# A change to a kernel

A Trainium2 kernel in Tile. Each change is traced through the code before it is run; then its result is given, and at the end why.

## The inputs

From the reference program:

~~~python
D_MODEL = 1024
BATCH = 1
SEQ = 512
DEPTH = 2
DEC_BATCH = 1
DEC_SEQ = 256
PAST_LEN = 128
N_MIXERS = 2
N_ATTN_LAYERS = (DEPTH + 1) // 2
N_CONV_LAYERS = DEPTH // 2
HEAD_DIM = 64
N_HEADS = D_MODEL // HEAD_DIM
N_KV_HEADS = N_HEADS // 4
Q_PER_KV = N_HEADS // N_KV_HEADS
WINDOW = 128
BLOCK = 128
N_BUCKETS = 32
MAX_DISTANCE = 128
CONV_WIDTH = 3
D_FF = 4 * D_MODEL
PLE_DIM = 256
EPS = 1e-6
NEG_INF = -1e30
kernel_name = "hybrid_swa_shortconv_encoder"
_drawn_inputs = setup_inputs
def setup_inputs(seed: int = 0) -> dict:
    key = jax.random.key(seed)
    ks = jax.random.split(key, 20)
    f32 = jnp.float32
    D = D_MODEL
    qkv_w = (N_HEADS + 2 * N_KV_HEADS) * HEAD_DIM
    def nrm(k, shape, scale):
        return jax.random.normal(k, shape, f32) * scale
    return {
        "x_prompt": nrm(ks[0], (BATCH, SEQ, D), 1.0),
        "x_sample": nrm(ks[1], (DEC_BATCH, DEC_SEQ, D), 1.0),
        "p_prompt": nrm(ks[2], (DEPTH, BATCH, SEQ, PLE_DIM), 1.0),
        "p_sample": nrm(ks[3], (DEPTH, DEC_BATCH, DEC_SEQ, PLE_DIM), 1.0),
        "rel_bias": nrm(ks[4], (N_BUCKETS, N_HEADS), 0.3),
        "attn_w_qkv": nrm(ks[5], (N_ATTN_LAYERS, D, qkv_w), D ** -0.5),
        "attn_w_o": nrm(ks[6], (N_ATTN_LAYERS, N_HEADS * HEAD_DIM, D), (N_HEADS * HEAD_DIM) ** -0.5),
        "attn_sink": nrm(ks[7], (N_ATTN_LAYERS, N_HEADS), 0.5),
        "conv_w_in": nrm(ks[8], (N_CONV_LAYERS, D, 3 * D), D ** -0.5),
        "conv_w": nrm(ks[9], (N_CONV_LAYERS, CONV_WIDTH, D), CONV_WIDTH ** -0.5),
        "conv_w_out": nrm(ks[10], (N_CONV_LAYERS, D, D), D ** -0.5),
        "mlp_w_up": nrm(ks[11], (DEPTH, D, D_FF), D ** -0.5),
        "mlp_w_down": nrm(ks[12], (DEPTH, D_FF, D), D_FF ** -0.5),
        "ple_w_gate": nrm(ks[13], (DEPTH, D, D), D ** -0.5),
        "ple_w_proj": nrm(ks[14], (DEPTH, PLE_DIM, D), PLE_DIM ** -0.5),
        "norm_mix": 1.0 + nrm(ks[15], (DEPTH, D), 0.05),
        "norm_mlp": 1.0 + nrm(ks[16], (DEPTH, D), 0.05),
        "norm_ple": 1.0 + nrm(ks[17], (DEPTH, D), 0.05),
        "final_norm": 1.0 + nrm(ks[18], (D,), 0.05),
    }
def setup_inputs(seed=0):
    import zlib
    import numpy as np
    out = dict(_drawn_inputs(seed))
    spreads = {}
    factors = {'attn_sink': 54.835, 'norm_ple': 6.243}
    for name, (base, spread) in spreads.items():
        noise = np.random.default_rng([zlib.crc32(name.encode()), seed]).standard_normal(out[name].shape)
        drawn = base * np.exp(spread * noise) if base else spread * noise
        out[name] = __import__('jax').numpy.asarray(drawn.astype(out[name].dtype))
    for name, factor in factors.items():
        out[name] = (out[name] * factor).astype(out[name].dtype)
    return out
~~~

## The kernel

This version passes the check below. Parts that the changes do not touch are left out, as marked.

~~~python
import itertools
from contextlib import ExitStack
import numpy as np
import concourse.bass as bass
import concourse.tile as tile
from concourse import mybir
from concourse._compat import with_exitstack
from concourse.masks import make_identity
F32 = mybir.dt.float32
F32R = mybir.dt.float32r
AF = mybir.ActivationFunctionType
ALU = mybir.AluOpType
PSUM = bass.MemoryType.PSUM
DRAM = bass.MemoryType.DRAM
P = 128
D = 1024
KB = D // P
SEQS = (512, 256)
T = sum(SEQS)
HEADS, KV, HD = 16, 4, 64
# ... lines 21 to 24 left out
CH = 1024
BM, BS, BO, BT, BL = 1, 3, 1, 2, 5
NA = 1
FG = 4
NG = FF // (FG * P)
H = T // 2
# ... lines 31 to 35 left out
def trunk_kernel(ctx: ExitStack, tc: tile.TileContext, a: dict, out: bass.AP):
# ... lines 37 to 40 left out
    slots = ctx.enter_context(tc.tile_pool(name="slots", bufs=1))
    wp = ctx.enter_context(tc.tile_pool(name="wp", bufs=2))
# ... lines 43 to 49 left out
    def tap(t, m):
        return vec[:, (7 + t) * KB + m : (7 + t) * KB + m + 1]
# ... lines 52 to 60 left out
    def split(hi, lo, src):
        first = act.activation(hi, src, AF.Copy)
        dve.tensor_tensor(lo, src, hi.bitcast(F32), ALU.subtract)
        return first.ins
    def fetch(src):
        raw = wp.tile([P, CH], F32, name="wraw", bufs=3)
        nc.sync.dma_start(raw[:, : src.shape[1]], src)
        return raw
    def weight(src, n, raw=None, tag="w"):
        m = CH if src is None else src.shape[1]
        if raw is None:
            raw = fetch(src)
        pool, bufs = (wp, 2) if tag == "w" else (more, 1)
        hi, lo = (pool.tile([P, CH], F32R, tag=f"{tag}{p}", name=f"{tag}{p}", bufs=bufs) for p in ("hi", "lo"))
        split(hi[:, :m], lo[:, :m], raw[:, :m])
        return blocks(hi[:, :m], n), blocks(lo[:, :m], n)
    BANKS = {"A": 4, "C": 2, "B": 2}
    def bank(tag, name):
        return psum.tile([P, 512], F32, tag=tag, name=name, bufs=BANKS[tag])
# ... lines 80 to 85 left out
    def both(name="mm", tag=None):
        return [t[:, :H] for t in fresh(name, 2, tag)]
    def pieces(ps):
        return [(t, H * i, H * i + H) for i, t in enumerate(ps)]
    def group2(ps, terms, first=True, last=True):
        n = len(terms)
        for i, (wh, wl, xh, xl) in enumerate(terms):
            for j, (w, x) in enumerate(((wh, xh), (wh, xl), (wl, xh))):
                for t, o, e in pieces(ps):
                    pe.matmul(t, lhsT=w, rhs=x[:, o:e], start=first and i == 0 and j == 0, stop=last and i == n - 1 and j == 2)
    def group(ps, terms, tokens=T):
# ... lines 97 to 108 left out
    more = None
    def slot(i, name, dt=F32R, n=T):
        return (slots if i < 32 else more).tile([P, n], dt, tag=f"S{i}", name=name)
    def big(name, dt=F32):
        nonlocal turn
        if more is None:
            return tmp.tile([P, T], dt, tag="t", name=name)
        turn += 1
        return tmp.tile([P, T], dt, tag=f"q{turn % 6}", name=name, bufs=1)
    def terms_of(w, xs, col=0):
        hi, lo = w
        c = slice(col, col + P)
        return [(wh[:, c], wl[:, c], xh, xl) for wh, wl, xh, xl in zip(hi, lo, *xs)]
# ... lines 122 to 124 left out
    class Norm:
        n = T
        def __init__(self, i, name, places, acc, rstd=None):
# ... lines 128 to 130 left out
        def block(self, m, xb):
            g = gain(self.i, m)
            hi, lo = (slot(self.places[8 * p + m], f"xs_{self.name}") for p in range(2))
            self.xs[0].append(hi[:])
            self.xs[1].append(lo[:])
            act.activation(hi[:], xb, AF.Copy, scale=g)
            dve.scalar_tensor_tensor(lo[:], xb, g, hi[:].bitcast(F32), ALU.mult, ALU.subtract)
            self.square(m, xb)
# ... lines 139 to 151 left out
        def acc_parts(self):
            ah, al = self.aside("ah", F32R), self.aside("al", F32R)
            self.last = split(ah, al, self.acc)
            return ah, al
        def table(self):
            if not self.ready:
                with tc.issue_after(self.last):
                    act.preload_act_table_set(EXP_LN)
            self.ready = True
        def sum_squares(self, psum, also=None, parts=None, tag=None):
            n = self.n
            ah, al = parts or self.acc_parts()
            terms = [(ones, ah), (ones, al)]
            if also is not None:
                sq = self.temp("sq")
                dve.tensor_tensor(sq, also, also, ALU.mult)
                terms.append((ones32, sq))
            if more is None:
                t = psum.tile([P, 1024], F32, tag="mm", name="ss")
                out = [(t[:, :512], 0, 512), (t[:, 512:n], 512, n)]
            else:
                out = pieces(both("ss", tag)) if n == T else [(fresh("ss")[:, :n], 0, n)]
            for t, o, e in out:
                for i, (w, z) in enumerate(terms):
                    pe.matmul(t, lhsT=w[:], rhs=z[:, o:e], start=i == 0, stop=i == len(terms) - 1)
            return out
        def rstd(self, psum, ss=None):
            for step in self.rstd_steps(psum, ss):
                step()
            return self.r
        def rstd_steps(self, psum, ss=None):
            n = self.n
            if ss is None:
                ss = self.sum_squares(psum)
# ... lines 186 to 198 left out
                    self.r = stat.tile([P, n], F32, tag="rstd", name=f"rstd_{self.name}")[:]
# ... lines 200 to 204 left out
    class Norm7(Norm):
        def __init__(self, i, name, places, aside, acc, rstd=None):
            super().__init__(i, name, places, acc, rstd)
            self.free, self.x12 = list(places), list(aside)
            self.xs = {k: {} for k in (*QS7.values(), "x12")}
        def place(self):
            return slot(self.free.pop(0), "xs7")
        def block(self, m, xb):
            g = gain(self.i, m)
            if m < KB // 2:
                for j, t in enumerate((self.place(), slot(self.x12.pop(0), "x12"))):
                    src = xb[:, j * H : j * H + H]
                    hi, lo = t[:, :H], t[:, H:]
                    act.activation(hi, src, AF.Copy, scale=g)
                    dve.scalar_tensor_tensor(lo, src, g, hi.bitcast(F32), ALU.mult, ALU.subtract)
                    self.xs[("x11", "x12")[j]][m] = hi, lo
            else:
                hi, lo = self.place(), self.place()
                act.activation(hi[:], xb, AF.Copy, scale=g)
                dve.scalar_tensor_tensor(lo[:], xb, g, hi[:].bitcast(F32), ALU.mult, ALU.subtract)
                for j, k in enumerate(("x21", "x22")):
                    self.xs[k][m - KB // 2] = hi[:, j * H : j * H + H], lo[:, j * H : j * H + H]
            self.square(m, xb)
        def combine(self, m):
            q1, q2 = big("q"), big("q")
            act.activation(q1[:], x(m), AF.Copy, scale=gain(self.i, m))
            act.activation(q2[:], x(m + KB // 2), AF.Copy, scale=gain(self.i, m + KB // 2))
            return Sums(q1, q2, [self.free.pop(0) for _ in range(4)], self.xs, m).steps()
    class Sums:
# ... lines 234 to 246 left out
        def high(self, i):
            t = [slot(self.places[2 * i + p], "t7") for p in range(2)]
            act.activation(t[0][:], (self.q1, self.q2)[i][:], AF.Copy)
            self.keep(t, (("t1", "t3"), ("t4", "t2"))[i])
            self.t = self.t + [t] if i else [t]
        def low(self, i):
            hi, lo = self.t[i]
            dve.tensor_tensor(lo[:], (self.q1, self.q2)[i][:], hi[:].bitcast(F32), ALU.subtract)
        def steps(self):
# ... lines 256 to 282 left out
    class Weights7:
        def __init__(self, src1, src2, plain=False):
# ... lines 285 to 289 left out
        def sums32(self):
            (r1, r2), a = self.raw, self.s[0]
            dve.tensor_tensor(a[:, :512], r1[:, :512], r2[:, :512], ALU.add)
            dve.tensor_tensor(a[:, 512:], a[:, :512], r2[:, 512:], ALU.add)
        def sums14(self):
            (r1, r2), (a, b) = self.raw, self.s
            dve.tensor_tensor(b[:, :512], r2[:, :512], r2[:, 512:], ALU.add)
            dve.tensor_tensor(b[:, 512:], r1[:, 512:], a[:, 512:], ALU.add)
        def high(self, group):
            self.due.add(group)
            names = self.GROUPS[group]
            if group in ("s32", "s14"):
                src = self.s[group == "s14"][:]
            else:
                src = self.raw[group != "direct"][:, CH - 512 * len(names) :]
            n = len(names) * 512
            if group == "s32" or (self.plain and group == "direct"):
                tag = "z"
            else:
                tag = "v" if group == "w22" else None
            if tag is None:
                hi, lo = (wp.tile([P, CH], F32R, name=f"w{p}", bufs=2) for p in ("hi", "lo"))
            else:
                hi, lo = (more.tile([P, n], F32R, tag=f"{tag}{p}", name=f"{tag}{p}", bufs=1) for p in ("hi", "lo"))
            act.activation(hi[:], src, AF.Copy)
            self.parts[group] = hi, lo, src
            for i, k in enumerate(names):
                c = slice(512 * i, 512 * i + 512)
                self.w[k] = hi[:, c], lo[:, c]
        def low(self, group):
            if group not in self.due:
                return
            self.due.remove(group)
            hi, lo, src = self.parts[group]
            dve.tensor_tensor(lo[:], src, hi[:].bitcast(F32), ALU.subtract)
        def split(self, group):
            self.high(group)
            self.low(group)
# ... lines 328 to 334 left out
    def product7(ps, w, key, xs, start, step=P, col=0):
        hi, lo = w.w[key]
        rhs = xs[QS7[key]]
        ks = [(slice(step * i + col, step * i + col + P), rhs[i]) for i in range(512 // step)]
        terms = [(hi[:, c], p) for c, ps_ in ks for p in ps_] + [(lo[:, c], ps_[0]) for c, ps_ in ks]
        for i, (a, b) in enumerate(terms):
            pe.matmul(ps, lhsT=a, rhs=b, start=start and i == 0, stop=i == len(terms) - 1, skip_group_check=True)
    pj = [dram.tile([KB, P, T], F32, name=f"pj{l}") for l in range(2)]
    def mixer_attention():
        s1, s2 = ExitStack(), ExitStack()
        psum = s2.enter_context(tc.tile_pool(name="psK", bufs=3, space=PSUM))
# ... lines 346 to 355 left out
        ET = mybir.EngineType
        order = {ET.Activation, ET.PE, ET.DVE, ET.SP}
        norm = Norm(0, "mix0", range(16, 32), 0)
        xs = norm.xs
# ... lines 360 to 372 left out
        def step(l, m, w, part, tag, vector):
            if tag == "L":
                t = ap.tile([P, T], F32, tag="L", name="pjs", bufs=BL)
            else:
                t = big("pjs")
            for ps, o, e in products(terms_of(w, part, col=m % 4 * P)):
                if vector:
                    dve.tensor_copy(t[:, o:e], ps)
                else:
                    act.activation(t[:, o:e], ps, AF.Copy)
            nc.sync.dma_start(pj[l][m], t[:])
        with tc.manual_schedule(engines=order):
            w0 = wp.tile([P, CH], F32, name="wraw", bufs=3)
# ... lines 386 to 404 left out
            hi = wp.tile([P, CH], F32R, name="whi", bufs=2)
# ... lines 406 to 422 left out
            bp = psum.tile([P, 512], F32, tag="S", name="bp", bufs=2)
# ... lines 424 to 428 left out
            ss = norm.sum_squares(psum)
        with s1:
# ... lines 431 to 485 left out
            def values(n):
# ... lines 487 to 493 left out
                src = ps[:, :256].rearrange("p (g d) -> p g d", g=KV)
# ... lines 495 to 502 left out
            psum = s1.enter_context(tc.tile_pool(name="psA", bufs=BM, space=PSUM))
# ... lines 504 to 507 left out
            def attend(g):
# ... lines 509 to 520 left out
                for s in SEQS:
                    hi_blk = lo_blk + s // P
                    for n in range(lo_blk, hi_blk):
# ... lines 524 to 529 left out
                        for hp in range(2):
                            L = ap.tile([P, 2, 384], F32, tag="L", name="L", bufs=BL)
                            for j in range(2):
                                h = REP * g + 2 * hp + j
                                S = psum.tile([P, 512], F32, tag="S", name="S", bufs=BS)
# ... lines 535 to 566 left out
                        O = psum.tile([P, 512], F32, tag="O", name="O", bufs=BO)
                        for b in range(nk):
# ... lines 569 to 578 left out
                            act.activation(ph[:], pt[:], AF.Copy)
# ... lines 580 to 583 left out
                        act.activation(ot[:], O[64:128, :], AF.Copy)
                        for j in range(2):
                            dst = heads[g][64 * j : 64 * j + 64, :, n * P : (n + 1) * P]
                            top = O[0:64, :].rearrange("p (c j q) -> p c j q", c=2, j=2)[:, :, j, :]
                            bot = ot[:].rearrange("p (c j q) -> p c j q", c=2, j=2)[:, :, j, :]
                            dve.tensor_tensor(dst, top, bot, ALU.add)
# ... lines 590 to 592 left out
            def split_heads(g):
                for i in range(2):
                    hi, lo = (slot(16 + 8 * p + 2 * g + i, "aos") for p in range(2))
                    split(hi[:], lo[:], heads[g][:, i, :])
                    aos[0].append(hi[:])
                    aos[1].append(lo[:])
            def output_part(m, w, col=0):
                for ps, o, e in products(terms_of(w, aos, col=col)):
                    dve.tensor_tensor(xa[m][:, o:e], xa[m][:, o:e], ps, ALU.add)
            def load_part(m0):
                for m in range(m0, m0 + 4):
                    xa[m] = slot(m, "xa", F32)
                    nc.sync.dma_start(xa[m][:], a["x"][m])
            def first_output():
                load_part(0)
                for j in range(2):
                    w = weight(a["w_o0"][j], 4)
                    for i in range(2):
                        output_part(2 * j + i, w, i * P)
            def second_output():
                split_heads(2)
                load_part(4)
                for m in range(4, KB):
                    output_part(m, weight(a["w_o1"][m - 4], 6))
            def keys1():
                keys(1, products(terms_of(weight(a["w_k"][1], KB), xs)))
            def projected():
                w = weight(a["proj"][1, 0], 2)
                for m in range(KB // 2):
                    step(1, m, w, part1, "t", False)
            part1 = [], []
            def inputs1():
                ps = [pair(2 + p, "p1", F32R) for p in range(2)]
                for k in range(2):
                    t = fetch(a["p"][1, :, k, :])
                    split(ps[0][:, k, :], ps[1][:, k, :], t[:, :T])
                    for p in range(2):
                        part1[p].append(ps[p][:, k, :])
            def begin_output():
                for g in range(2):
                    split_heads(g)
            beside = {
                (0, 5): (inputs1, keys1),
                (1, 5): (projected,),
                (2, 5): (begin_output, first_output),
            }
            for g in range(KV - 1):
                for n in range(2):
                    beside[g, 2 + 2 * n] = (lambda c=2 * g + 2 + n: queries(c),)
            for g in range(KV):
                attend(g)
            second_output()
            split_heads(3)
        return xa, aos
    xa, aos = mixer_attention()
    psum = ctx.enter_context(tc.tile_pool(name="ps", bufs=8, space=PSUM))
    more = ctx.enter_context(tc.tile_pool(name="more", bufs=1))
    tmp = ctx.enter_context(tc.tile_pool(name="tmpB", bufs=1))
    pairs = [main.tile([P, 2, T], F32, tag=f"x{j}", name="x") for j in range(KB // 2)]
    def x(m, o=0, n=T):
        return pairs[m // 2][:, m % 2, o : o + n]
    def add(m, ps, src=None):
        src = x(m) if src is None else src
# ... lines 656 to 665 stand in the diff
    def up_chunk(l, u):
        f = 4 * (u // 2) + u % 2
        return Weights7(a["up"][l, f], a["up"][l, f + 2], plain=u < PLAIN[l])
    PLAIN = 2, 2
    def weave(*chains):
        for steps in itertools.zip_longest(*chains):
            for step in steps:
                if step:
                    step()
    def first_chunk(l, norm, early):
        w = []
        def behind(i):
            if i == 4:
                w.append(up_chunk(l, 0))
            if i == 6:
                w[0].split("direct")
            if i == 7:
                w[0].split("second")
            if i % 2 and i // 2 < early:
                weave(norm.combine(i // 2))
        return w, behind
    ET = mybir.EngineType
    def second_inputs(places):
        part = [], []
        ws = []
        def behind(i):
            if i < 2:
                raw = fetch(a["p"][1, :, i, :])
                hi, lo = (slot(places[2 * i + p], "p1") for p in range(2))
                split(hi[:], lo[:], raw[:, :T])
                part[0].append(hi[:])
                part[1].append(lo[:])
            elif i == 3:
                ws.append(weight(a["proj"][1, 1], 2))
            elif i == 5:
                ws.append(up_chunk(0, 0))
            elif i == 7:
                ws[1].split("second")
        def product(m):
            ps = both("pj", "ABCA"[m])
            group2(ps, terms_of(ws[0], part, col=m * P))
            return ps
        return behind, product, ws
    def ahead(norm, product, w, places):
        ps = []
        def copied(m):
            t = slot(places[m], "pjs", F32)
            for f, o, e in pieces(ps[m]):
                act.activation(t[:, o:e], f, AF.Copy)
            nc.sync.dma_start(pj[1][KB // 2 + m], t[:])
        w.split("direct")
        for m in range(KB // 2):
            ps.append(product(m))
            if m > 0:
                copied(m - 1)
        parts = norm.acc_parts()
        norm.table()
        weave(norm.combine(0))
        copied(m)
        weave(norm.combine(1))
        return parts
    def mlp(l, norm, nxt, w, places, early, product=None):
        xs = norm.xs
        r = parts = None
        todo = list(range(early, KB // 2))
        groups = [{k: {} for k in QS7.values()} for _ in range(NG)]
        pend = []
        def rectified(t, src, o, e, op):
            dve.scalar_tensor_tensor(t[:, o:e], src, 0.0, r[:, o:e], op, ALU.mult)
        def squared(t):
            act.activation(t[:], t[:], AF.Square)
        def acts_of(u, y1, y2, rest):
            own = places[7 * (u % 2) : 7 * (u % 2) + 7]
# ... lines 739 to 755 left out
        def late(n=1):
            for _ in range(n):
                if pend:
                    pend.pop(0)()
        def up_plain(u, w, make, then):
# ... lines 761 to 770 left out
            for n, (i, ks, sides) in enumerate(order):
# ... lines 772 to 784 left out
                if n == 0:
                    v = make()
                    if not known and not parts:
                        parts = norm.acc_parts()
# ... lines 789 to 794 left out
                    if product and not known:
                        ss = norm.sum_squares(psum, parts=parts, tag="C")
                elif n == 1:
                    if not product and not known:
                        ss = norm.sum_squares(psum, parts=parts, tag="C")
                    if v.plain and not soon:
                        v.split("direct")
                    steps = [] if known else norm.rstd_steps(psum, ss)
# ... lines 803 to 820 left out
        def up(u, w, make, then):
            first = u == PLAIN[l]
# ... lines 823 to 827 left out
            seven = isinstance(v, Weights7)
# ... lines 829 to 871 left out
        def down(g, h, w, make, then):
            xg = groups[g]
            top, low = ([x(4 * h + 2 * i + s) for s in range(2)] for i in range(2))
# ... lines 875 to 887 left out
            if h == 0:
                late()
            v = make()
            a = [bank("A", "a")[:, :H] for _ in range(2)]
            products(a, "w11", True)
            c = copies("C", a)
            w.split("w22")
            v.sums32()
            b = [bank("B", "b")[:, :H] for _ in range(2)]
            products(b, "s3", True)
            p = big("p")
            for i in range(2):
                act.activation(p[:, i * H : i * H + H], b[i], AF.Copy)
            products(a, "s2", False)
            d = copies("B", a)
            for i in range(2):
                t = low[i].rearrange("p (a n) -> p a n", a=2)
                q = p[:, None, i * H : i * H + H].broadcast_to([P, 2, H])
                dve.tensor_tensor(t, t, q, ALU.subtract)
            v.sums14()
            v.high("s32")
            products(c, "w12", False)
            added(top, 0, c, ALU.add)
            v.high("direct")
            products(a, "s1", False)
            added(low, H, a, ALU.subtract)
            v.low("direct")
            products(d, "w22", False)
            added(low, 0, d, ALU.subtract)
            products(a, "s4", False)
            added(top, H, a, ALU.add)
            return v
        def last_down(chunks, then):
            late(9)
            src = [groups[NG - 1]["whole"][k] for k in ((0, 0), (1, 0), (0, 1), (1, 1))]
            for j in range(KB // 2):
                if j + 1 < KB // 2:
                    chunks.append(then(j + 1))
                ps = [both(), both()]
                ts = [terms_of(chunks[j], [[t[p] for t in src] for p in range(2)], col=i * P) for i in range(2)]
                for i, part in ((0, 0), (1, 0), (0, 1), (1, 1)) if j == 0 else ((0, None), (1, None)):
                    if part is None:
                        group2(ps[i], ts[i])
                    else:
                        group2(ps[i], (ts[i][::2], ts[i][:0:-2])[part], part == 0, part == 1)
                    if part != 0:
                        m = 2 * j + i
                        add(m, ps[i])
                        nxt.block(m, x(m))
        ups = [(up if u >= PLAIN[l] else up_plain, u) for u in range(2 * NG)]
        jobs = ups[:2]
        for g in range(NG - 1):
            jobs += [ups[2 * g + 2], (down, g, 0), (down, g, 1), ups[2 * g + 3]]
        with tc.manual_schedule(engines={ET.Activation, ET.PE, ET.DVE}):
            if product:
                parts = ahead(norm, product, w, places[5:7] + places[12:])
                todo = todo[2:]
            for i, (job, *args) in enumerate(jobs):
                def make():
                    if i + 1 == len(jobs):
                        return None
                    what, *n = jobs[i + 1]
                    if what is not down:
                        return up_chunk(l, *n)
                    k = (KB // 2) * n[0] + 2 * n[1]
                    return Weights7(a_down[k], a_down[k + 1])
                a_down = a["down"][l]
                w = job(*args, w, make, lambda j: weight(a["down"][l, (NG - 1) * (KB // 2) + j], FG))
            last_down(w, lambda j: weight(a["down"][l, (NG - 1) * (KB // 2) + j], FG))
    def gate(w, xs, o, n):
        ts = terms_of(w, [[t[:, o : o + n] for t in p] for p in xs])
        if n == T:
            gp = both("gate")
            group2(gp, ts)
            return pieces(gp)
        gp = fresh("gate")
# ... lines 964 to 970 stand in the diff
            dve.tensor_tensor(t[:, i:e], ps, r[:, o + i : o + e], ALU.mult)
        nxt.gated = act.activation(t[:, :n], t[:, :n], AF.Sigmoid).ins
        dve.tensor_tensor(t[:, :n], pr[:, :n], t[:, :n], ALU.mult)
# ... lines 974 to 985 stand in the diff
        for m in range(KB):
            if m < 2:
                w = weight(a["gate"][1, m], KB)
            else:
                raw, i = fetch(a["gate"][1, m]), m - 2
                most = [slot(full[6 * p + i], "gw")[:] for p in range(2)]
                less = [rest[p][i // 3][:, i % 3 * (CH - T) : (i % 3 + 1) * (CH - T)] for p in range(2)]
                split(*most, raw[:, :T])
                split(*less, raw[:, T:])
                w = tuple(blocks(most[p], T // P) + blocks(less[p], (CH - T) // P) for p in range(2))
            ws.append(w)
        s0, s1 = SEQS
        first, second = Last(0, s0, *finals[0]), Last(s0, s1, *finals[1])
        def product(fin, m):
            return gate(ws[m], norm.xs, fin.o, fin.n)
        def block(fin, m, gp=None):
            return gated(1, m, gp or product(fin, m), r, fin.o, fin.n, fin, prs)
        gps = [product(first, m) for m in range(2)]
        r = norm.rstd(psum)
        for m in range(KB):
            first.square(m, block(first, m, gps[m] if m < 2 else None))
        groups = ((0, 3), (3, 3), (6, 2))
        held = [slot(i, "y", F32)[:, : n * s1].rearrange("p (m n) -> p m n", m=n) for i, (_, n) in zip(ys, groups)]
        y = {m + i: t[:, i, :] for t, (m, n) in zip(held, groups) for i in range(n)}
        outs = [more.tile([P, CH], F32, tag=tag, name="o", bufs=1) for tag in ("sum0", "sum1", "zhi", "zlo")]
        left = list(range(KB))
        adds = []
        def gate_of(m):
            [(ps, _, _)] = product(second, m)
            pr = slot(prs[m % 3], "pr", F32)
            nc.sync.dma_start(pr[:, :s1], pj[1][m, :, s0:])
            t = big("gt")
            dve.tensor_tensor(t[:, :s1], ps, r[:, s0:], ALU.mult)
            second.gated = act.activation(t[:, :s1], t[:, :s1], AF.Sigmoid).ins
            return t, pr
        def added(m, t, pr):
            dve.tensor_tensor(t[:, :s1], pr[:, :s1], t[:, :s1], ALU.mult)
            dve.tensor_tensor(x(m, s0, s1), x(m, s0, s1), t[:, :s1], ALU.add)
        def squared(m):
            if m == 0:
                return act.activation(second.acc, x(m, s0, s1), AF.Square)
            sq = second.temp("sq")
            act.activation(sq, x(m, s0, s1), AF.Square)
            adds.append(lambda: dve.tensor_tensor(second.acc, second.acc, sq, ALU.add))
        def stored(n):
            for _ in range(n):
                i = left.pop(0)
                o = outs[i // 2][:, i % 2 * s0 : i % 2 * s0 + s0]
                dve.scalar_tensor_tensor(o, x(i, 0, s0), gain(6, i), rf, ALU.mult, ALU.mult)
                nc.sync.dma_start(out[i, :, :s0], o)
        ET = mybir.EngineType
        with tc.manual_schedule(engines={ET.Activation, ET.PE, ET.DVE}):
            parts = first.acc_parts()
            for m in range(KB):
                t, pr = gate_of(m)
                if m == 0:
                    ss = first.sum_squares(psum, parts=parts)
                while adds:
                    adds.pop(0)()
                if 2 <= m < 5:
                    stored(2 if m < 4 else 1)
                added(m, t, pr)
                if m == 0:
                    steps = first.rstd_steps(psum, ss)
                    steps.pop(0)()
                if m < KB - 1:
                    squared(m)
                    act.activation(y[m], x(m, s0, s1), AF.Copy, scale=gain(6, m))
                for step in steps:
                    step()
                steps = []
                rf = first.r
                if m == 5:
                    stored(1)
                if m == KB - 2:
                    adds.pop(0)()
                    parts = second.acc_parts()
            second.last = second.gated
            second.table()
            ss = second.sum_squares(psum, also=x(m, s0, s1), parts=parts)
            dve.tensor_scalar(y[m], x(m, s0, s1), gain(6, m), None, ALU.mult)
            stored(1)
            logs, newton, result = second.rstd_steps(psum, ss)
            logs()
            stored(1)
            newton()
            result()
            rf = second.r
# ... lines 1074 to 1128 stand in the diff
    w2 = weight(a["w_o2"], 2, tag="z")
    for i, m in enumerate(PAIRED):
        if i == 1:
            w += [weight(a["w_o0"][3], 4)] * 2
        ps = both()
        if m < KB // 2:
            group2(ps, terms_of(w[m], [p[4:] for p in aos], col=m % 2 * P))
        else:
            group2(ps, terms_of(w2, [p[6:] for p in aos], col=(m - 4) * P))
        add(m, ps, xa[m])
        n1.block(m, x(m))
# ... lines 1140 to 1150 stand in the diff
        n5,
        full=xs1[17:] + act1[:1],
        rest=act1[1:5],
        prs=act1[5:8],
        ys=act1[8:11],
        finals=((act1[11], act1[12]), (act1[13], xs1[16])),
    )
def _t5_onehot():
    steps = np.array([1, 2, 3, 4, 5, 6, 7, 8, 12, 16, 23, 32, 46, 64, 91])
    rel = np.arange(512) - 255
    n = np.abs(rel)
    bucket = np.where(rel > 0, 16, 0) + (n[:, None] >= steps[None, :]).sum(1)
    inside = n <= 128
    onehot = np.zeros((32, 512), np.float32)
    onehot[bucket[inside], np.nonzero(inside)[0]] = 1.0
    mask = np.where(inside, 0.0, NEG).astype(np.float32)[None, :]
    return onehot, mask
def _layout(i):
    c = np.ascontiguousarray
    f = {k: np.asarray(v) for k, v in i.items()}
    def cols(w):
        k, m = w.shape
        return c(w.reshape(k // P, P, m // P, P).transpose(2, 1, 0, 3).reshape(m // P, P, k))
    def rows(w, n, step):
        k, m = w.shape
        g = k // (n * P)
        return c(
            w.reshape(g, n, P, m // step, step).transpose(0, 3, 2, 1, 4).reshape(g * (m // step), P, n * step)
        )
    qkv, wo = f["attn_w_qkv"][0], f["attn_w_o"][0]
    x = np.concatenate([f["x_prompt"][0].T, f["x_sample"][0].T], 1)
# ... lines 1182 to 1187 left out
    return {
# ... lines 1189 to 1198 left out
        "w_o0": rows(wo[:, :512], 4, 256),
        "w_o1": cols(wo[:768, 512:]),
        "w_o2": rows(wo[768:, 512:], 2, 512)[0],
        "w_in": cols(f["conv_w_in"][0]),
        "w_out": cols(f["conv_w_out"][0]),
        "up": c(np.stack([cols(w) for w in f["mlp_w_up"]])),
# ... lines 1205 to 1208 left out
def kernel(**inputs):
# ... lines 1210 to 1213 left out
    for name, v in _layout(inputs).items():
        arrays[f"in_{name}"] = v
        args[name] = nc.dram_tensor(f"in_{name}", v.shape, mybir.dt.from_np(v.dtype), kind="ExternalInput").ap()
    out = nc.dram_tensor("out", (KB, P, T), F32, kind="ExternalOutput").ap()
# ... lines 1218 to 1221 left out
    s0 = SEQS[0]
    return np.ascontiguousarray(y[:, :s0].T)[None], np.ascontiguousarray(y[:, s0:].T)[None]
~~~

## The check

Each version is built for the chip and then run in the instruction-level simulator with its race detector on. The run must end, and the outputs must be finite and agree with the reference within bounds. A version can fail by a data race, a semaphore race, a deadlock, NaN or inf, wrong values, a read of memory that it has not written, or a refusal by the build. The simulator fills memory that was never written with NaN and refuses most reads of bytes that still belong to an earlier tile. Tile gives a tile its slot at its first write; tiles of one tag take their slots in the order in which the code first writes them, while other ready work may be reordered; a deadlock over slots is found when the kernel is built.

## Change 1, to the kernel above

~~~diff
--- before.py
+++ after.py
@@ -656,10 +656,11 @@
         for t, o, e in pieces(ps):
             dve.tensor_tensor(x(m)[:, o:e], src[:, o:e], t, ALU.add)
     PAIRED = [m + i for m in range(KB // 2) for i in (0, KB // 2)]
-    def project_add(w, src, norm, behind):
+    def project_add(w, src, norm, behind, first):
         for i, m in enumerate(PAIRED):
             ps = both()
-            group2(ps, terms_of(weight(w[m], KB), src))
+            ts = terms_of(first if i == 0 else weight(w[m], KB), src)
+            group2(ps, [ts[k] for k in (*PAIRED[:6], *PAIRED[:5:-1])])
             add(m, ps)
             norm.block(m, x(m))
             behind(i)
@@ -964,7 +965,7 @@
         group(gp, ts, n)
         return [(gp[:, :n], 0, n)]
     def gated(l, m, gp, r, o, n, nxt, places):
-        pr = slot(places[m % 3], "pr", F32)
+        pr = places(m) if callable(places) else slot(places[m % 3], "pr", F32)
         nc.sync.dma_start(pr[:, :n], pj[l][m, :, o : o + n])
         t = big("gt")
         for ps, i, e in gp:
@@ -974,12 +975,15 @@
         xb = x(m, o, n)
         dve.tensor_tensor(xb, xb, t[:, :n], ALU.add)
         return xb
-    def ple(norm, nxt, places):
+    def ple(norm, nxt, behind):
+        def place(m):
+            return more.tile([P, CH], F32, tag=("sum0", "sum1", "zhi")[m % 3], name="pr", bufs=1)
         r = None
-        for m in range(KB):
+        for i, m in enumerate(PAIRED):
             gp = gate(weight(a["gate"][0, m], KB), norm.xs, 0, T)
             r = norm.rstd(psum) if r is None else r
-            nxt.block(m, gated(0, m, gp, r, 0, T, nxt, places))
+            nxt.block(m, gated(0, m, gp, r, 0, T, nxt, place))
+            behind(i)
     def last_ple(norm, full, rest, prs, ys, finals):
         rest = [[slot(rest[2 * p + i], "gwr") for i in range(2)] for p in range(2)]
         ws = []
@@ -1074,55 +1078,205 @@
             for yb, (m, n) in zip(held, groups):
                 dve.tensor_tensor(yb, yb, rf[:, None, :].broadcast_to([P, n, s1]), ALU.mult)
                 nc.sync.dma_start(out[m : m + n, :, s0:].rearrange("m p t -> p m t"), yb)
-    def mixer_conv(norm, nxt, places, held, behind):
-        ys = [], []
-        r = None
+    def conv_weights(kind, p, plain=False):
+        f = (KB, 2 * KB, 0)[kind] + p
+        return Weights7(a["w_in"][f], a["w_in"][f + KB // 2], plain)
+    def conv_head(norm):
+        w = []
+        def behind(i):
+            if i in (1, 3):
+                weave(norm.combine(i // 2))
+            if i == 4:
+                w.append(conv_weights(0, 0, True))
+            if i == 6:
+                w[0].split("direct")
+        return w, behind
+    def mixer_conv(norm, w, held, finals, places, outs):
+        xs = norm.xs
+        s0, s1 = SEQS
         Z = T + 3
-        for m in range(KB):
-            cp = both("c")
-            group2(cp, terms_of(weight(a["w_in"][KB + m], KB), norm.xs))
-            up = both("u")
-            group2(up, terms_of(weight(a["w_in"][2 * KB + m], KB), norm.xs))
-            if r is None:
-                r = norm.rstd(psum)
-                r2 = slot(held[4], "rstd2", F32)
-                act.activation(r2[:], r, AF.Square)
-            c = big("c")
-            for t, o, e in pieces(cp):
-                dve.tensor_tensor(c[:, o:e], t, r2[:, o:e], ALU.mult)
-            z = slot(held[m % 2], "z", F32, Z)
-            y = slot(held[2 + m % 2], "y", F32, Z)
-            s0, s1 = SEQS
+        z, y = ([slot(held[2 * j + i], "zy"[j], F32, Z) for i in range(2)] for j in range(2))
+        r2 = slot(held[4], "rstd2", F32)
+        for i in range(2):
             for o in (0, s0 + 1, T + 2):
-                nc.gpsimd.memset(z[:, o : o + 1], 0.0)
-            for o, e in ((0, H), (H, s0), (s0, T)):
-                k, i = 1 + (o >= s0), o // H
-                dve.tensor_tensor(z[:, o + k : e + k], c[:, o:e], up[i][:, o - i * H : e - i * H], ALU.mult)
-            n = T + 1
-            dve.tensor_scalar(y[:, :n], z[:, 0:n], tap(0, m), None, ALU.mult)
-            dve.scalar_tensor_tensor(y[:, :n], z[:, 1 : 1 + n], tap(1, m), y[:, :n], ALU.mult, ALU.add)
-            dve.scalar_tensor_tensor(y[:, :n], z[:, 2 : 2 + n], tap(2, m), y[:, :n], ALU.mult, ALU.add)
-            bp = both("b")
-            group2(bp, terms_of(weight(a["w_in"][m], KB), norm.xs))
-            b = big("b")
-            for t, o, e in pieces(bp):
-                dve.tensor_tensor(b[:, o:e], t, r[:, o:e], ALU.mult)
-            dve.tensor_tensor(b[:, :s0], b[:, :s0], y[:, :s0], ALU.mult)
-            dve.tensor_tensor(b[:, s0:], b[:, s0:], y[:, s0 + 1 : n], ALU.mult)
-            hi, lo = (slot(places[8 * p + m], "ys") for p in range(2))
-            split(hi[:], lo[:], b[:])
-            ys[0].append(hi[:])
-            ys[1].append(lo[:])
-        project_add(a["w_out"], ys, nxt, behind)
+                nc.gpsimd.memset(z[i][:, o : o + 1], 0.0)
+        jobs = [(kind, p) for p in range(KB // 2) for kind in range(3)]
+        pend, kept, done = [], {}, {}
+        ys = [None] * KB, [None] * KB
+        parts_of = iter(places)
+        def late(n=1):
+            for _ in range(n):
+                if pend:
+                    pend.pop(0)()
+        def split_out(m):
+            hi, lo = (slot(next(parts_of), "ys") for _ in range(2))
+            split(hi[:], lo[:], done.pop(m)[:])
+            ys[0][m], ys[1][m] = hi[:], lo[:]
+        def taps(i, p):
+            m, n = p + i * (KB // 2), T + 1
+            yr = []
+            def second(t):
+                dve.scalar_tensor_tensor(y[i][:, :n], z[i][:, t : t + n], tap(t, m), y[i][:, :n], ALU.mult, ALU.add)
+            def times():
+                yr.append(big("yr"))
+                kept["yr", i] = yr[0]
+                dve.tensor_tensor(yr[0][:, :s0], y[i][:, :s0], r[:, :s0], ALU.mult)
+            return [
+                lambda: act.activation(y[i][:, :n], z[i][:, 0:n], AF.Copy, scale=tap(0, m)),
+                lambda: second(1),
+                lambda: second(2),
+                times,
+                lambda: dve.tensor_tensor(yr[0][:, s0:], y[i][:, s0 + 1 : n], r[:, s0:], ALU.mult),
+            ]
+        def zpart(i, src, o, e, at=0):
+            k = 1 + (o >= s0)
+            dve.tensor_tensor(z[i][:, o + k : e + k], kept["c", i][:, o:e], src[:, o - at : e - at], ALU.mult)
+        def top(kind, p, ps, o):
+            if kind == 0:
+                if o == 0:
+                    kept["c", 0] = big("c1")
+                dve.tensor_tensor(kept["c", 0][:, o : o + H], ps, r2[:, o : o + H], ALU.mult)
+            elif kind == 1:
+                for f, e in ((0, H),) if o == 0 else ((H, s0), (s0, T)):
+                    zpart(0, ps, f, e, o)
+                if o:
+                    pend.extend(taps(0, p))
+            else:
+                if o == 0:
+                    t = big("b1") if p == KB // 2 - 1 else slot(finals.pop(0), "b", F32)
+                    done[p] = t
+                t = done[p]
+                dve.tensor_tensor(t[:, o : o + H], ps, kept["yr", 0][:, o : o + H], ALU.mult)
+        def low(kind, p, ps, q, o):
+            if o:
+                kept["low"] = big("low")
+            t = kept["low"]
+            dve.tensor_tensor(t[:, o : o + H], ps, q, ALU.add)
+            if o:
+                return
+            if kind == 0:
+                kept["c", 1] = t
+                dve.tensor_tensor(t[:], t[:], r2[:], ALU.mult)
+            elif kind == 1:
+                zpart(1, t, 0, s0)
+                zpart(1, t, s0, T)
+                pend.extend(taps(1, p))
+            else:
+                f = big("b2") if p == KB // 2 - 1 else slot(finals.pop(0), "b", F32)
+                dve.scalar_tensor_tensor(f[:], t[:], -1.0, kept["yr", 1][:], ALU.mult, ALU.mult)
+                done[p + KB // 2] = f
+        def plain(w, v):
+            ps = [both(f"c{i + 1}", "BC"[i]) for i in range(2)]
+            for n, (i, ks) in enumerate([(i, ks) for i in range(2) for ks in ((0, 6), (6, 8))]):
+                for k in range(*ks):
+                    m, h = PAIRED[k] % (KB // 2), PAIRED[k] // (KB // 2)
+                    c = slice(P * m, P * m + P)
+                    hi, lo = w.w[f"w{i + 1}{h + 1}"]
+                    for j, (wt, part) in enumerate(((hi, 0), (hi, 1), (lo, 0))):
+                        for o in range(2):
+                            pe.matmul(
+                                ps[i][o],
+                                lhsT=wt[:, c],
+                                rhs=xs[f"x{h + 1}{1 + o}"][m][part],
+                                start=k == 0 and j == 0,
+                                stop=k == KB - 1 and j == 2,
+                            )
+                if n == 0:
+                    parts = norm.acc_parts()
+                    norm.table()
+                    weave(norm.combine(2), [lambda: w.split("second")])
+                elif n == 1:
+                    ss = norm.sum_squares(psum, parts=parts, tag="A")
+                    steps = norm.rstd_steps(psum, ss)
+                    steps[0]()
+                    weave(norm.combine(3), [v.sums32, v.sums14, lambda: v.split("direct")])
+                    for step in steps[1:]:
+                        step()
+                    act.activation(r2[:], norm.r, AF.Square)
+                elif n == 2:
+                    v.split("s32")
+                    kept["c", 0], kept["c", 1] = big("c1"), big("c2")
+                    for o in range(2):
+                        c = slice(H * o, H * o + H)
+                        dve.tensor_tensor(kept["c", 0][:, c], ps[0][o], r2[:, c], ALU.mult)
+                else:
+                    for o in range(2):
+                        c = slice(H * o, H * o + H)
+                        dve.scalar_tensor_tensor(kept["c", 1][:, c], ps[1][o], -1.0, r2[:, c], ALU.mult, ALU.mult)
+            return norm.r
+        def seven(kind, p, w, v, first, last):
+            w.low("s32")
+            w.split("s14")
+            late()
+            a = bank("A", "a")[:, :H]
+            product7(a, w, "w11", xs, True)
+            late()
+            c = bank("A" if first else "C", "c")[:, :H]
+            act.activation(c, a, AF.Copy)
+            late()
+            w.split("w22")
+            late()
+            b = bank("A" if first else "B", "b")[:, :H]
+            product7(b, w, "s3", xs, True)
+            q = big("p")[:, :H]
+            act.activation(q, b, AF.Copy)
+            late(2)
+            if v:
+                v.sums32()
+            product7(a, w, "s2", xs, False)
+            d = bank("B", "d")[:, :H]
+            act.activation(d, a, AF.Copy)
+            late(2)
+            if v:
+                v.sums14()
+                v.high("s32")
+            late(len(pend))
+            product7(c, w, "w12", xs, False)
+            if v:
+                v.high("direct")
+            top(kind, p, c, 0)
+            product7(a, w, "s1", xs, False)
+            low(kind, p, a, q, H)
+            if v:
+                v.low("direct")
+            if last:
+                for m in list(done):
+                    if m != p:
+                        split_out(m)
+            product7(d, w, "w22", xs, False)
+            low(kind, p, d, q, 0)
+            product7(a, w, "s4", xs, False)
+            top(kind, p, a, H)
+        ET = mybir.EngineType
+        with tc.manual_schedule(engines={ET.Activation, ET.PE, ET.DVE}):
+            for i, (kind, p) in enumerate(jobs):
+                v = conv_weights(*jobs[i + 1]) if i + 1 < len(jobs) else None
+                if i == 0:
+                    r = plain(w, v)
+                else:
+                    if v is None:
+                        wo = weight(a["w_out"][PAIRED[0]], KB)
+                    seven(kind, p, w, v, i == 1, v is None)
+                w = v
+            split_out(KB - 1)
+            split_out(KB // 2 - 1)
+        project_add(a["w_out"], ys, *outs, first=wo)
     class Last(Norm):
         def __init__(self, o, n, acc, rstd):
             self.o, self.n = o, n
             super().__init__(6, f"final{o}", (), acc, rstd)
     xs0 = [*range(32, 42), *range(8, 15), *range(7), *range(16, 20)]
     act0 = [7, *range(20, 24), 28, 29, *range(24, 28), 15, 30, 31]
-    held = xs0[17:] + act0 + [xs0[16]]
-    xs1 = held[:20] + xs0[:8]
-    act1 = xs0[8:15] + held[20:] + [xs0[15]]
+    rest = xs0[17:] + act0
+    old = xs0[:16]
+    xs3, aside3 = rest[:20] + old[:8], rest[20:24]
+    held = old[8:13]
+    finals = old[13:] + rest[20:23]
+    parts = [rest[23], xs0[16], rest[24], finals[0], finals[1], xs3[0], xs3[7], finals[2]]
+    parts += [xs3[14], finals[3], xs3[17], finals[4], xs3[3], xs3[4], xs3[10], xs3[11]]
+    others = [i for i in rest + old if i not in parts]
+    xs1 = others[:20] + parts[:8]
+    act1 = parts[8:15] + others[20:] + parts[15:]
     n1 = Norm7(2, "mlp0", xs0, act0[7:11], act0[11])
     behind, product, w0 = second_inputs(xs0[24:])
     w = [weight(a["w_o0"][2], 4)] * 2
@@ -1140,11 +1294,12 @@
         behind(i)
     n2 = Norm(4, "ple0", xs0[:16], xs0[16])
     mlp(0, n1, n2, w0[1], act0, 0, product)
-    n3 = Norm(1, "mix1", xs0[17:] + act0[:5], act0[5])
-    ple(n2, n3, act0[6:9])
+    n3 = Norm7(1, "mix1", xs3, aside3, rest[24])
+    wc, behind = conv_head(n3)
+    ple(n2, n3, behind)
     n4 = Norm7(3, "mlp1", xs1, act1[7:11], act1[11])
     w1, behind = first_chunk(1, n4, 2)
-    mixer_conv(n3, n4, xs0[:16], act0[9:14], behind)
+    mixer_conv(n3, wc[0], held, finals[:], parts, (n4, behind))
     n5 = Norm(5, "ple1", xs1[:16], xs1[16])
     mlp(1, n4, n5, w1[0], act1, 2)
     last_ple(
~~~

### Trace

1. Hunks in order.
 - `project_add` takes `first` and sums its terms in `PAIRED` order with the last two swapped.
 - `gated` accepts a callable for `pr`.
 - `ple` walks `PAIRED`, puts `pr` in tags `sum0`/`sum1`/`zhi` of `more`, and calls `behind`.
 - `conv_weights` and `conv_head` are new.
 - `mixer_conv` becomes one plain job plus eleven seven-product jobs under `manual_schedule`. It uses `slot`, `big` (q0 to q5), PSUM tags A4/B2/C2, and weight tags `whi`/`wlo` (bufs 2), `z*`, `v*`, `sum*`.
 - The slot lists `xs3`, `finals`, `parts` are new, and `held`, `xs1`, `act1` are redefined.
 - The calls of `n3`, `ple` and `mixer_conv` change.

2. Term order. `(*PAIRED[:6], *PAIRED[:5:-1])` is 0,4,1,5,2,6, then indices 7 and 6, giving 7,3. All eight blocks occur once, so the sum is complete.

3. `pr` tags in `ple`. m%3 over `PAIRED` is 0,1,1,2,2,0,0,1. `w[0].split("direct")` at i=6 takes `zhi` because the chunk is plain. The last `pr` in `zhi` is m=2 at i=4, and i=7 uses `sum1`. No live overlap.

4. Does `n3` overwrite `n2.xs` (slots 32..41, 8..13) while gates still read it? Trips take from `xs3`: i=0 index 0; i=1 indices 1,2 and combine(0) 3..6; i=2 index 7; i=3 indices 8,9 and combine(1) 10..13; i=4 14; i=5 15,16; i=6 17; i=7 18,19. Only indices 20..27 (slots 32..39) belong to `n2`, and combine(2) and combine(3) take them inside `plain`, after every gate. Closed.

5. Signs. `sums32` forms w11+w21 and then adds w22; `sums14` forms w21+w22 and w12 plus the previous sum. That is the seven-product scheme with the second row negated, so its low output is minus the truth; `down` subtracts it. In `plain` the low output is direct, and `c2` is multiplied by -1.0. For p≥1 the three low factors are each negative and the last step multiplies by -1.0, giving plus. For p=0, `c2` is negative as well, so the same product is plus. The signs agree.

6. The rotation of `big`. From job 1 on: p, low; then yr1, p, yr0, low; then p, c1, low. The widest span is the last job: yr1, p, yr0, b1, low, b2 are six consecutive tags, and `b2` reads `yr1` and `low`, neither of which shares its tag. The sixth neighbour fits exactly. Temporaries inside the norm steps are in left-out lines.

7. Slots at the end. `done` order is 0,4,1,5,2,6 in 11,12,13,26,27,15. The split pairs are (30,14), (31,11), (12,0), (16,13), (22,26), (29,27). Each reused final was read by the previous `split_out`. Slots 0,16,22,29 hold x11 blocks, whose last product `w11` is already issued. Slots 26,27,15,30 held x12, which only `plain` reads. Closed.

8. PSUM. `plain` holds B2 and C2, and `ss` takes A2. Job 1 takes a, c, b from A (three of four) and d from B, which is freed at n==2. Copies into c and d are followed by matmuls with `start` false. By the Trainium skill's PSUM page, these add only where the written bits are set. The banks' earlier users `both` wrote columns 0..383, the same H columns, so those bits are set.

9. Weight buffers in a middle job. `direct` and `s14` take no tag of their own: `wp.tile([P, CH], F32R, name=f"w{p}", bufs=2)`. That is the `whi`/`wlo` pair that `weight` names through `tag=f"{tag}{p}"`. On entry to `seven`, w's `direct` holds one buffer; `w.split("s14")` takes the other, freed by the previous job's `s4`. After `product7(c, w, "w12", ...)`, `direct` is dead and `v.high("direct")` takes its buffer. Two buffers are exactly enough.

10. The last job (kind 2, p=3). Before `seven`, the code runs `wo = weight(a["w_out"][PAIRED[0]], KB)`, whose `split` writes a `whi` and a `wlo`. Is one free for it and another for `s14`?
 - Buffer one is w's `direct`, written in the preceding job by `v.high("direct")` and needed until `w12`.
 - Buffer two was the preceding job's `s14`; once its `s4` is over, `wo` takes it.
 - `wo` is next read in `project_add`, after all of `seven`.
 - `w.split("s14")` then asks for a third `whi`.
 
 Only finishing `w12` can free one. Product `w12` accumulates into c, which `act.activation(c, a, AF.Copy)` writes. That copy stands behind the `s14` activation on ScalarE, and the block fixes the order of `Activation`, `PE` and `DVE`. So the `s14` activation waits for `w12`, `w12` waits for the copy, and the copy waits for the `s14` activation. The cycle is closed.

11. Could another tag break it? `high` gives `z` only to `s32` or plain `direct`, and `v` only to `w22`; the last chunk is built with `plain` False. `GROUPS` is left out, but the only groups split for this chunk are `direct`, `s32`, `s14` and `w22`, so `w12` can come only from `direct`. The raw buffers do not matter here: w holds two and `wo` takes the third.

12. Forecast. Signs, slots, PSUM bits and the `big` rotation close as far as printed. The one fault is the third claimant on a two-buffer weight tag in the last convolution job. It does not depend on timing, since the manual order fixes it, so the build should find the slot deadlock before anything runs. The residual doubt is whether untagged tiles named `whi` share the tag `whi`.

Verdict before the run: it deadlocks (chance of passing: 12 in 100).

### Result

The version deadlocked.

~~~text
DeadlockException: Deadlock detected!
Tile whi_10393 (needed by I-10395, InstActivation from kernel.py::314) is waiting for a slot of tag 'whi' (without tag= or offset=, a tile's tag is its name) of pool 'wp' (bufs=2); all of that tag's slots are held by whi_10338, whi_10388.
Tile wraw_10755 (needed by I-10756, InstDMACopy from kernel.py::67) is waiting for a slot of tag 'wraw' (without tag= or offset=, a tile's tag is its name) of pool 'wp' (bufs=3); all of that tag's slots are held by wraw_10262, wraw_10607, wraw_10688.
If the tiles on a line above must be live at the same time, raise bufs= for their tag or give some of them another tag.
  line 1373, in kernel: with tile.TileContext(nc) as tc:
~~~

## Trying a fix

Step 10 found it: whi_10393 fits the `s14` high part, line 314, with bufs=2 held by whi_10338, likely `direct`, and whi_10388, `wo`. wraw_10755 merely queues behind. Splitting `wo` after `w12` frees a buffer; its fetch can stay early.

~~~diff
--- before.py
+++ after.py
@@ -1241,4 +1241,5 @@
                 v.low("direct")
             if last:
+                kept["wo"] = weight(a["w_out"][PAIRED[0]], KB, kept["raw"])
                 for m in list(done):
                     if m != p:
@@ -1256,10 +1257,10 @@
                 else:
                     if v is None:
-                        wo = weight(a["w_out"][PAIRED[0]], KB)
+                        kept["raw"] = fetch(a["w_out"][PAIRED[0]])
                     seven(kind, p, w, v, i == 1, v is None)
                 w = v
             split_out(KB - 1)
             split_out(KB // 2 - 1)
-        project_add(a["w_out"], ys, *outs, first=wo)
+        project_add(a["w_out"], ys, *outs, first=kept["wo"])
     class Last(Norm):
         def __init__(self, o, n, acc, rstd):
~~~

At the new place `w12` and `s1` are already in the fixed order, so `direct` has no later reader: `wo` takes its buffer while `s14` keeps the other for `s4`. The raw tile is the third of three, and no product inside `seven` needs `wo`. The remaining risk is a second fault in the slot lists, the PSUM tags or the `big` rotation, which the build never reached; the trace's count makes that the smaller part. Chance of passing: 80 in 100.

The patched version was refused by the build.

~~~text
ValueError: Slice must be None, int, slice, DynSlice, or RuntimeValue
  line 1375, in kernel: trunk_kernel(tc, args, out)
  line 1303, in trunk_kernel: mixer_conv(n3, wc[0], held, finals[:], parts, (n4, behind))
  line 1260, in mixer_conv: seven(kind, p, w, v, i == 1, v is None)
  line 1243, in seven: kept["wo"] = weight(a["w_out"][PAIRED[0]], KB, kept["raw"])
~~~

### A second try, on top of the first

The first try's cause was not tested: its patch fell short, because its own new line stopped the trace before any slot was allocated. The message names `kept["wo"] = weight(a["w_out"][PAIRED[0]], KB, kept["raw"])` in `seven`. There `a = bank("A", "a")[:, :H]` makes `a` local, a PSUM view, so the string "w_out" is taken as a slice and refused. The outer `a` is the input dictionary, which the job loop still sees when it fetches. A repair can split the fetched tile without naming the dictionary inside `seven`. `weight` allows that: with `src` None it takes m = CH = 1024, and a block of `w_out` from `cols` is k = 1024 wide, so the columns and the KB = 8 blocks stay the same. The place behind `w12` stays, for the slot reason given before.

~~~diff
--- before.py
+++ after.py
@@ -1241,5 +1241,5 @@
                 v.low("direct")
             if last:
-                kept["wo"] = weight(a["w_out"][PAIRED[0]], KB, kept["raw"])
+                kept["wo"] = weight(None, KB, kept["raw"])
                 for m in list(done):
                     if m != p:
~~~

The name clash is gone, and `weight` with None reads the full 1024 columns that the early fetch wrote. The `whi` and `wlo` demand is then two at every point of the last job: `direct` with `s14`, then `wo` with `s14`. What the refusal hid is still open: slot lists, the `big` rotation and values have not yet been run, and some of their users are in left-out lines. The counts of the trace favour a pass. Chance of passing: 80 in 100.

The patched version passed the check.

The run confirms that the build finds an order and that the outputs agree, on the check alone; the patched version was not run on a chip. The patch cures the fault for the check. It gives up splitting `wo` before the last `seven`, while its fetch stays early. The first message names line 314, which is the activation in `high`, but no group. That whi_10393 is `s14`, whi_10338 `direct` and whi_10388 `wo` is read from the tag choice in `high` and the order of the code. That `w12` comes from `direct` rests on `GROUPS`, which is left out.

## Why change 1 failed

The rule comes from the message: "without tag= or offset=, a tile's tag is its name". So `high`'s untagged tiles and `weight`'s tiles draw on one tag with bufs=2. With both buffers held under a fixed engine order, the waiting write must not stand ahead of an instruction that the freeing read needs. Before the change `mixer_conv` used each `weight` in the `group2` beside it, with no `direct` held across a hoisted load and no manual order in that function.

On a chip. The build stops while the instructions are being ordered, so no program exists and nothing reaches a chip.

The trace in hindsight. The forecast was right, and by the real cause. Step 10 decided it. The recount confirms the `pr` tags 0,1,1,2,2,0,0,1, the first twenty `xs3` indices in `ple`, the six split pairs, and the six `big` tags from `yr1` to `b2`.

The message settles step 12's doubt, that untagged tiles named `whi` share that tag.

Steps 5, 7, 9, 10 and 11 lean on the left-out `GROUPS` and `QS7`. The deadlock agrees with steps 9 and 11 that the `whi` tile of `direct` is still held when `s14` asks for one. The patched version passes with the signs, slot lists and `big` rotation unchanged, which bears out what steps 5, 6 and 7 conclude, as far as the check reaches; none of them was tested alone.

To carry over. When the first write of a tile, here the split of a weight, is moved ahead of a job under a fixed engine order, count the live tiles of its tag, untagged ones by name, at each first write up to the last read of the oldest. Check whether that last read needs an instruction queued behind the waiting write.
